# A change to a kernel

A Trainium2 kernel in Tile. Each change is traced through the code before it is run; then its result is given, and at the end why.

## The inputs

From the reference program:

~~~python
D_MODEL = 1024
BATCH = 1
SEQ = 256
DEPTH = 2
CHUNK = 64
Q_BLOCK = 128
HEAD_DIM = 64
FOX_HEADS = 8
FOX_DIM = FOX_HEADS * HEAD_DIM
GLA_HEADS = 4
GLA_DK = 64
GLA_DV = 128
GLA_QK = GLA_HEADS * GLA_DK
GLA_V = GLA_HEADS * GLA_DV
GLA_RANK = 16
GLA_TAU = 16.0
MIX_WIDTH = FOX_DIM + GLA_V
IN_COLS = 3 * FOX_DIM + FOX_HEADS + 2 * GLA_QK + 2 * GLA_V + GLA_RANK
S5_GROUP = 16
S5_GROUPS = D_MODEL // S5_GROUP
S5_STATE = 64
D_FF = 2816
N_EXPERTS = 8
TOP_K = 2
EXPERT_FF = 2816
N_EVEN = (DEPTH + 1) // 2
N_ODD = DEPTH // 2
EPS = 1e-6
DEPTH_2 = 1
CTX_LEN = 256
GRID_W = 64
N_MOD = 6
DA_HEADS = 8
DA_QK = 64
DA_V = 2 * DA_QK
DA_QK_COLS = DA_HEADS * 2 * DA_QK
DA_WIDTH = DA_HEADS * DA_V
ROPE_THETA = 10000.0
ROPE_FREQS = DA_QK // 4
RW_HEADS = 16
RW_HEAD = 64
RW_WIDTH = RW_HEADS * RW_HEAD
RW_W_LORA = 64
RW_A_LORA = 64
RW_G_LORA = 128
RW_SHIFT_CH = 3 * RW_WIDTH + RW_W_LORA + RW_A_LORA + RW_G_LORA
RW_LN_EPS = 64e-5
L2_EPS = 1e-12
N_BRANCH = 2
PEER_HEADS = 8
def setup_inputs(seed=0):
    out = dict(first_inputs(seed))
    for name, value in second_inputs(seed + 1).items():
        if name != "x":
            out[name + "_2"] = value
    return out
def setup_inputs(seed=0):
    import zlib
    import numpy as np
    out = dict(_drawn_inputs(seed))
    spreads = {}
    factors = {'e_gla_b2': 7.483,
     'e_gla_norm': 3.203,
     'o_norm_mix': 4.398,
     'o_mod_mix_b': 3.004,
     'o_lam_re': 64.0,
     'o_b_re': 2.898,
     'o_c_im': 2.9,
     'b_mod_2': 2.897,
     'norm1_g_2': 4.469,
     'q_norm_g_2': 8.0,
     'k_norm_g_2': 8.0,
     'diff_out_g_2': 39.144,
     'rw_w_up_2': 22.558,
     'rw_a_up_2': 4.417,
     'rw_ln_g_2': 55.464,
     'rw_ln_b_2': 64.0,
     'norm2_g_2': 23.744,
     'diff_lambda_2': 2.7,
     'rw_k_a_2': 2.767}
    for name, (base, spread) in spreads.items():
        noise = np.random.default_rng([zlib.crc32(name.encode()), seed]).standard_normal(out[name].shape)
        drawn = base * np.exp(spread * noise) if base else spread * noise
        out[name] = jnp.asarray(drawn.astype(out[name].dtype))
    for name, factor in factors.items():
        out[name] = (out[name] * factor).astype(out[name].dtype)
    return out
~~~

## The kernel

This version passes the check below. Parts that the changes do not touch are left out, as marked.

~~~python
import math
from contextlib import ExitStack
import numpy as np
import concourse.bass as bass
import concourse.tile as tile
from concourse import mybir
F32, F32R = mybir.dt.float32, mybir.dt.float32r
U32 = mybir.dt.uint32
I32 = mybir.dt.int32
AF = mybir.ActivationFunctionType
OP = mybir.AluOpType
AX = mybir.AxisListType
PSUM, DRAM = bass.MemoryType.PSUM, bass.MemoryType.DRAM
T = 256
D = 1024
KT = 8
EPS = 1e-6
NEG = -1.0e30
# ... lines 19 to 24 stand in the diff
    for _n in (4, 2, 1):
        while _u >= _n:
            PARTS.append((_r, _s, 32 * _n))
            _s += 32 * _n
            _u -= _n
TURN = [(r, g) for a, b in ((0, 5), (0, 6)) for i in range(3) for r, g in ((a, i + 3 * (b - 5)), (b, 2 * i), (b, 2 * i + 1))]
TURN += [(r, g) for g in range(6) for r in (1, 7)] + [(r, g) for r in (2, 3, 4) for g in range(6)]
def cols(v):
    v = np.asarray(v, np.float32).reshape(-1)
    return np.ascontiguousarray(v.reshape(-1, 128).T)
def xlay(x):
    return np.ascontiguousarray(x.T.reshape(-1, 128, x.shape[0]).transpose(1, 0, 2))
def wlay(w, g=256):
    k, n = w.shape
    return np.ascontiguousarray(w.reshape(k // 128, 128, n // g, g).transpose(2, 1, 0, 3))
def host(inp):
    g = {k: np.asarray(v) for k, v in inp.items()}
    A = {}
    pv = {}
    A["x"] = xlay(g["x"][0])
    eye = np.eye(128, dtype=np.float32)
    A["ident"] = eye
    s = np.arange(128)
    A["cmask"] = np.where(s[None, :] <= s[:, None], 0.0, NEG).astype(np.float32)
    oh = np.zeros((128, 8 * 128), np.float32)
    for h in range(8):
        oh[32 + h, h * 128:(h + 1) * 128] = 1.0
    A["onehot8"] = oh[32:40]
    lm = np.zeros((128, 8, 128), np.uint32)
    for i, L in enumerate((64, 32, 16, 8, 4, 2, 1)):
        blk = s // (2 * L)
        up = (s // L) % 2
        lm[:, i, :] = (blk[:, None] == blk[None, :]) & (up[:, None] == 0) & (up[None, :] == 1)
    lm[:, 7, :] = np.eye(128)
    A["lmask"] = lm
    mw = np.concatenate([wlay(g[n][0]) for n in ("e_mod_mix_w", "e_mod_ffn_w", "o_mod_mix_w", "o_mod_ffn_w", "w_mod_2")])
    A["mods"] = mw.reshape(18, 4, 128, 4, 2, 256).transpose(0, 3, 2, 1, 4, 5)
    pv["modb"] = np.concatenate([cols(g[n]) for n in ("e_mod_mix_b", "e_mod_ffn_b", "o_mod_mix_b", "o_mod_ffn_b", "b_mod_2")], 1)
    pv["c"] = cols(g["c"])
    pv["c2"] = cols(g["c_2"])
    pv["cctx"] = cols(g["c_ctx_2"])
    for n in ("e_norm_mix", "e_norm_ffn", "o_norm_mix", "o_norm_ffn", "final_norm", "norm1_g_2", "norm2_g_2"):
        pv[n] = cols(g[n])
    w = g["e_w_in"][0]
    fq, fk, fv, ff, gq, gk, gv, gg, glr = np.split(w, np.cumsum([512, 512, 512, 8, 256, 256, 512, 512]), axis=1)
    small = np.zeros((1024, 64), np.float32)
    small[:, 0:16] = glr
    small[:, 32:40] = ff
    A["e_small"] = wlay(small, 64)[0]
    A["e_in"] = wlay(np.concatenate([fq, fk, fv, gq, gk, gv, gg], axis=1))
    fb = np.zeros((128, 1), np.float32)
    fb[32:40, 0] = g["e_fox_fb"][0]
    pv["fox_fb"] = fb
    A["gla_w2"] = g["e_gla_w2"][0]
    pv["gla_b2"] = cols(g["e_gla_b2"])
    pv["gla_norm"] = cols(g["e_gla_norm"])
    A["e_o"] = wlay(g["e_w_o"][0])
    A["e_gu"] = np.concatenate([wlay(g["e_ffn_gate"][0], 128), wlay(g["e_ffn_up"][0], 128)], axis=3)
    A["e_dn"] = g["e_ffn_down"][0].reshape(11, 2, 128, 1024).transpose(0, 2, 1, 3)
    A["s5_in"] = wlay(g["o_w_in"][0])
    A["s5_glu"] = wlay(g["o_w_glu"][0])
    A["s5_o"] = wlay(g["o_w_o"][0])
    def stl(v):
        return np.ascontiguousarray(v.reshape(32, 128).T)
    lr, li = g["o_lam_re"][0], g["o_lam_im"][0]
    ldt = g["o_log_dt"][0]
    pv["s5_lr"], pv["s5_li"] = stl(lr), stl(li)
    pv["s5_dt"] = stl(np.repeat(ldt[:, None], 64, axis=1))
    pv["s5_dtc"] = np.repeat(ldt, 16).reshape(8, 128).T
    pv["d_skip"] = cols(g["o_d_skip"])
    def chl(v):
        return np.repeat(v.reshape(8, 8, 64), 16, axis=1).transpose(1, 0, 2)
    A["s5_lamc"] = np.stack([chl(lr), chl(li)], axis=1)
    A["s5_bc"] = np.stack([g[n][0].transpose(0, 2, 1).reshape(8, 128, 64).transpose(1, 0, 2) for n in ("o_b_re", "o_b_im")], axis=1)
    A["s5_bs"] = np.stack([g[n][0].reshape(32, 128, 16).transpose(1, 0, 2) for n in ("o_b_re", "o_b_im")], axis=1)
    A["s5_cs"] = np.stack([g[n][0].transpose(0, 2, 1).reshape(32, 128, 16).transpose(1, 0, 2) for n in ("o_c_re", "o_c_im")], axis=1)
    pv["par16"] = np.stack([(s // 16) % 2 == 0, (s // 16) % 2 == 1], axis=1).astype(np.float32)
    pv["par64"] = np.stack([s < 64, s >= 64], axis=1).astype(np.float32)
# ... lines 103 to 107 left out
    pv["caps"] = np.tile(np.array([32 * u for u in UNITS], np.float32), (128, 1))
    pv["offs"] = np.tile(np.array([32 * sum(UNITS[:r]) for r in range(8)], np.float32), (128, 1))
    pv["tiebrk"] = np.tile(7.0 - np.arange(8, dtype=np.float32), (128, 1))
    pv["rowslot"] = np.stack([s0 + s % n for _, s0, n in PARTS], axis=1).astype(np.float32)
    A["iotas"] = np.tile(np.arange(NSLOT, dtype=np.float32), (128, 1))
# ... lines 113 to 164 left out
    off, parts, o = {}, [], 0
    for n, v in pv.items():
        off[n] = (o, v.shape[1])
        o += v.shape[1]
        parts.append(v)
    A["pv"] = np.concatenate(parts, axis=1)
# ... lines 171 to 176 left out
class Slots:
    def __init__(self, parts, cols=slice(None)):
        self.parts, self.cols = parts, cols
        self.each = parts[0].hi.shape[1]
    def __getitem__(self, i):
        if isinstance(i[1], slice):
            return Slots(self.parts, i[2])
        c = i[2] if len(i) > 2 else self.cols
        return self.parts[i[1] // self.each][:, i[1] % self.each, c]
class K:
    def __init__(self, ctx, tc, A, off, out, stop=None):
        self.ctx, self.tc, self.nc, self.A, self.off, self.out, self.stop = ctx, tc, tc.nc, A, off, out, stop
        self.P = ctx.enter_context(tc.tile_pool(name="persist", bufs=1))
# ... lines 190 to 195 left out
        return self.ps[bank or self.bank].tile([128, 512], F32, tag="b", name=f"{name}{self.n}")
    def banks(self, c, **n):
        self.ps = {b: c.enter_context(self.tc.tile_pool(name=f"psum_{b}{self.n}", bufs=k, space=PSUM)) for b, k in n.items()}
        self.bank = next(iter(n))
        self.nt = c.enter_context(self.tc.tile_pool(name=f"norm{self.n}", bufs=1, side="right"))
    def wslot(self, src, shape=(128, 8, 256)):
        self.n += 1
        t = self.W.tile([128, 2048], F32, tag="w", name=f"w{self.n}")
        size = int(np.prod(shape[1:]))
        v = t[:, :size]
        if len(shape) == 3:
            v = v.rearrange("p (a b) -> p a b", a=shape[1])
        self.nc.sync.dma_start(v, src)
        return v
    def const(self, name, shape, dt=F32):
        t = self.P.tile(list(shape), dt, name="c_" + name)
# ... lines 212 to 216 left out
    def setup(self):
        nc, P = self.nc, self.P
        self.pv = self.const("pv", [128, sum(n for _, n in self.off.values())])
# ... lines 220 to 229 left out
        self.mod = P.tile([128, 144], F32, name="mod")
        self.modc = P.tile([128, 48], F32, name="modc")
    def conds(self, p):
        nc = self.nc
        sc = p.tile([128, 24], F32, name="silu_c")
        o = self.off["c"][0]
        nc.scalar.activation(sc, self.pv[:, o:o + 24], AF.Silu)
        self.c1 = p.tile([128, KT, 32], F32, name="c1")
        nc.vector.tensor_copy(self.c1, sc[:, 0:8].rearrange("p (k o) -> p k o", o=1).to_broadcast([128, KT, 32]))
        self.c2 = p.tile([128, KT, 32], F32, name="c2")
        nc.vector.tensor_copy(self.c2[:, :, 0:16], sc[:, 8:16].rearrange("p (k o) -> p k o", o=1).to_broadcast([128, KT, 16]))
        nc.vector.tensor_copy(self.c2[:, :, 16:32], sc[:, 16:24].rearrange("p (k o) -> p k o", o=1).to_broadcast([128, KT, 16]))
    def mods(self, g0, g1, later=True):
        nc = self.nc
        ob = self.off["modb"][0]
        for g in range(g0, g1):
            second = g >= 12
            c = self.c2 if second else self.c1
            ps = self.psum("mod")
# ... lines 249 to 262 left out
            nc.vector.tensor_add(self.mod[:, 8 * g:8 * g + 8].rearrange("p (j i) -> p j i", i=2), v[:, :, :, 0], b)
# ... lines 264 to 269 left out
    def modscale(self, norm, scale, name):
        t = self.P.tile([128, KT], F32, tag="modscale", name=name, bufs=2)
        self.nc.vector.scalar_tensor_tensor(t, scale, 1.0, self.pvec(norm), op0=OP.add, op1=OP.mult)
        return t
    def rstd(self, ps, n=T, scale=1.0, eps=None, name="rs"):
# ... lines 275 to 278 left out
        nc.scalar.activation(t[:, :n], ps, AF.Sqrt, bias=self.eps if eps is None else eps, scale=scale)
        nc.vector.reciprocal(t[:, :n], t[:, :n])
        return t[:, :n]
    def norm(self, x, scale, shift, out, gain=None, eps=None):
# ... lines 283 to 285 left out
        ps = self.psum("ms")
        for k in range(KT):
            sq = self.nt.tile([128, T], F32, tag="sq", name=f"sq{n}_{k}", bufs=4)
            nc.scalar.activation(sq, x[:, k], AF.Square, scale=1.0 if gain is None else gain[:, k:k + 1])
            nc.tensor.matmul(ps[:, :T], self.ones_d, sq, start=k == 0, stop=k == KT - 1)
        r = self.rstd(ps[:, :T], eps=eps)
        for k in range(KT):
# ... lines 293 to 295 left out
            if shift is None:
                nc.scalar.activation(o, t, AF.Copy, scale=scale[:, k:k + 1])
            else:
                nc.scalar.activation(o, t, AF.Identity, scale=scale[:, k:k + 1], bias=shift[:, k:k + 1])
            if isinstance(out, Pair):
                self.split(o, out[:, k])
        return out
    def pair(self, p, shape, name, tags=(None, None), **kw):
        return Pair(*(p.tile(shape, F32R, name=name + n, **({"tag": t} if t else {}), **kw) for n, t in zip("hl", tags)))
    def mm(self, ps, w, h, start, stop, **kw):
        mm = self.nc.tensor.matmul
        if isinstance(h, Pair):
            mm(ps, w.hi, h.hi, start=start, stop=False, **kw)
            mm(ps, w.hi, h.lo, start=False, stop=False, **kw)
            mm(ps, w.lo, h.hi, start=False, stop=stop, **kw)
        elif isinstance(w, Pair):
            mm(ps, w.hi, h, start=start, stop=False, **kw)
            mm(ps, w.lo, h, start=False, stop=stop, **kw)
        else:
            mm(ps, w, h, start=start, stop=stop, **kw)
    def wT(self, ps, w, h, kt=KT):
        for k in range(kt):
            self.mm(ps, w[:, k], h[:, k], k == 0, k == kt - 1)
    def split(self, x, out, eng=None):
        self.nc.scalar.copy(out.hi, x)
        (eng or self.nc.vector).tensor_sub(out.lo, x, out.hi)
        return out
    def split_k(self, x, out):
        for k in range(x.shape[1]):
            self.split(x[:, k], out[:, k])
        return out
    def wpair(self, src, eng=None):
        _, a, b = src.shape
        n, m = min(a, self.load // b), min(a, 512 // b)
        parts = []
        for i in range(0, a, n):
# ... lines 332 to 334 left out
            for j in range(0, n, m):
                o = self.pair(self.Wh, [128, m, b], f"w{self.n}{j}", ("wh", "wl"))
                parts.append(self.split(w[:, j:j + m], o, eng))
        return Slots(parts)
# ... lines 339 to 348 left out
    def logsig(self, pool, z, name):
        nc = self.nc
        a = pool.tile(list(z.shape), F32, tag="lsa_" + name, name="lsa_" + name)
        return a
    def layer0_mix(self):
        nc, tc, A = self.nc, self.tc, self.A
        self.mods(0, 2, False)
        mod = self.mod
        sc = self.modscale("e_norm_mix", mod[:, 8:16], "sc0")
        with ExitStack() as c:
# ... lines 359 to 367 left out
            h = self.norm(self.x, sc, mod[:, 0:8], self.pair(p, [128, KT, T], "h0"))
# ... lines 369 to 374 left out
            nc.scalar.activation(lg[r, 0], ps[r, :T], AF.Identity, bias=self.pvec("fox_fb")[r])
# ... lines 376 to 379 left out
            nc.scalar.activation(lg[r, 1], lg[r, 1], AF.Ln, bias=1.0)
# ... lines 381 to 386 left out
            for m in range(2):
                pg = self.psum("la")
                nc.tensor.matmul(pg[:, :T], w2[:, 128 * m:128 * m + 128], glr, start=True, stop=True)
                nc.scalar.activation(la[:, m], pg[:, :T], AF.Identity, bias=self.pvec("gla_b2", m))
            nc.vector.scalar_tensor_tensor(t0, la, -1.0, la, op0=OP.mult, op1=OP.min)
            nc.scalar.activation(t0, t0, AF.Exp)
            nc.scalar.activation(t0, t0, AF.Ln, bias=1.0)
# ... lines 394 to 400 left out
            for s in range(2):
                ws = self.wpair(ein[s])
                for m in range(2):
                    ps = self.psum("fq")
                    self.wT(ps[:, :T], ws[:, :, 128 * m:128 * m + 128], h)
                    nc.scalar.activation(fq[:, 2 * s + m], ps[:, :T], AF.Copy, scale=0.125)
# ... lines 407 to 426 left out
            for m in range(2):
                ps = self.psum("gq")
                self.wT(ps[:, :T], ws[:, :, 128 * m:128 * m + 128], h)
                nc.scalar.activation(gq[:, m], ps[:, :T], AF.Copy, scale=0.125)
# ... lines 431 to 445 left out
            mix = self.split_k(mix, self.pair(p, [128, KT, T], "mix"))
            self.resid(mix, A["e_o"], mod[:, 16:24])
    def tokmajor(self, out, h, srcs):
        for s, src in enumerate(srcs):
            ws = self.wpair(src)
            for t in range(2):
                ps = self.psum("tm")
                for k in range(KT):
                    self.mm(ps[:, :256], h[:, k, 128 * t:128 * t + 128], ws[:, k, :], k == 0, k == KT - 1)
                self.nc.vector.tensor_copy(out[:, t, 256 * s:256 * s + 256], ps[:, :256])
    def fox_head(self, tp, hd, fq, fk, fv, lg, oneh, cmask, mix):
        nc = self.nc
        hp, o = hd // 2, 64 * (hd % 2)
        pt = self.psum("pT")
        for qt in range(2):
# ... lines 461 to 463 left out
            nc.tensor.matmul(s[:, :nk], fq[o:o + 64, hp, q0:q0 + 128], fk[o:o + 64, hp, :nk], start=True, stop=False)
# ... lines 465 to 469 left out
            nc.scalar.activation(e[:, :nk], s[:, :nk], AF.Exp, bias=nm[:, 0:1], accum_out=nm[:, 1:2])
# ... lines 471 to 480 left out
        nc.scalar.copy(mix[o:o + 64, hp, :], po[o:o + 64, :256])
    def gla(self, p, tp, gq, gk, gv, gg, b, lmask, mix):
# ... lines 483 to 525 left out
        for hp in range(2):
            ps = self.psum("go")
            for j in range(2):
                hd = 2 * hp + j
                v0, v1 = (gv[:, t, 128 * hd:128 * hd + 128] for t in range(2))
                nc.tensor.matmul(ps[:, 256 * j:256 * j + 128], v0, ad[:, j, hp], start=True, stop=True)
                nc.tensor.matmul(ps[:, 256 * j + 128:256 * j + 256], v0, ao[:, j, hp], start=True, stop=False)
                nc.tensor.matmul(ps[:, 256 * j + 128:256 * j + 256], v1, ad[:, j, 2 + hp], start=False, stop=True)
            nc.vector.tensor_copy(o_[:, 2 * hp:2 * hp + 2], ps.rearrange("p (h t) -> p h t", h=2))
            nc.scalar.activation(sq[:, 2 * hp:2 * hp + 2], o_[:, 2 * hp:2 * hp + 2], AF.Square)
            pm = self.psum("gm")
            nc.tensor.matmul(pm, ones_v, sq[:, 2 * hp:2 * hp + 2], start=True, stop=True)
            r = self.rstd(pm, 512)
            nc.vector.tensor_mul(o_[:, 2 * hp:2 * hp + 2], o_[:, 2 * hp:2 * hp + 2], r.rearrange("p (h t) -> p h t", h=2))
            nc.vector.scalar_tensor_tensor(mix[:, 4 + 2 * hp:6 + 2 * hp], o_[:, 2 * hp:2 * hp + 2], self.pvec("gla_norm", 0),
                                           gg[:, 2 * hp:2 * hp + 2], op0=OP.mult, op1=OP.mult)
    def layer0_ffn(self):
        nc, tc, A, mod = self.nc, self.tc, self.A, self.mod
        sc = self.modscale("e_norm_ffn", mod[:, 32:40], "sc1")
        with ExitStack() as c:
            p = c.enter_context(tc.tile_pool(name="ffn", bufs=1))
            tp = c.enter_context(tc.tile_pool(name="ffnt", bufs=2))
            h = self.norm(self.x, sc, mod[:, 24:32], self.pair(p, [128, KT, T], "h1"))
# ... lines 549 to 551 left out
            for f2 in range(FT // 2):
# ... lines 553 to 555 left out
                g = self.split_k(g, self.pair(tp, [128, 2, T], f"gp{f2}", ("gh", "gl")))
                ws = self.wpair(A["e_dn"][f2].rearrange("p a (b c) -> p (a b) c", b=2))
                for a in range(2):
                    for m in range(KT):
                        self.mm(accs[m // 2][:, T * (m % 2):T * (m % 2) + T], ws[:, 2 * a + m // 4, 128 * (m % 4):128 * (m % 4) + 128], g[:, a],
# ... lines 561 to 564 left out
            assert next(tables, None) is None
            for m in range(KT):
                nc.vector.scalar_tensor_tensor(self.x[:, m], accs[m // 2][:, T * (m % 2):T * (m % 2) + T], mod[:, 40 + m:41 + m], self.x[:, m],
                                               op0=OP.mult, op1=OP.add)
    def swiglu(self, tp, ws, h, out):
        nc = self.nc
        self.n += 1
        ps = self.psum("gu")
# ... lines 573 to 577 left out
    def s5_a(self, p, lr, li, dt, n, name):
# ... lines 579 to 593 left out
        nc.scalar.activation(co, t1, AF.Sin, bias=self.halfpi)
# ... lines 595 to 617 left out
    def s5_tables(self, p):
# ... lines 619 to 628 left out
        with tc.tile_pool(name="s5pre", bufs=1) as q:
# ... lines 630 to 651 left out
        with tc.tile_pool(name="s5pre2", bufs=1) as q:
# ... lines 653 to 694 left out
            tb = self.s5t
# ... lines 696 to 699 left out
            v.memset(tb[:, :, 0, 0:1], 1.0)
            v.memset(tb[:, :, 1, 0:1], 0.0)
            tmp = q.tile([128, 32, 64], F32, tag="big", name="tmp64")
            for i in range(7):
                n = 1 << i
                self.cmul(nc.gpsimd if i > 4 else v, tb[:, :, 0, n:2 * n], tb[:, :, 1, n:2 * n], tb[:, :, 0, 0:n], tb[:, :, 1, 0:n],
# ... lines 706 to 708 left out
    def layer1_mix(self):
        nc, tc, A, mod = self.nc, self.tc, self.A, self.mod
        v = nc.vector
        sc = self.modscale("o_norm_mix", mod[:, 56:64], "sc2")
        with ExitStack() as c:
            p = c.enter_context(tc.tile_pool(name="s5", bufs=1))
            tp = c.enter_context(tc.tile_pool(name="s5t", bufs=2))
            h = self.norm(self.x, sc, mod[:, 48:56], self.pair(p, [128, KT, T], "h2", ("hh", "hl")))
# ... lines 717 to 727 left out
            for t8 in range(8):
                py = self.psum("y")
                nc.tensor.matmul(py[:, :128], self.s5k[:, t8], u2[:, t8, 0], start=True, stop=False, skip_group_check=True)
                for hb in range(2):
# ... lines 732 to 741 left out
                    for r in range(2):
                        tb = self.s5t[:, i0 + r]
# ... lines 744 to 747 left out
                        v.tensor_mul(p1, tb, ev[:, 0:1].to_broadcast([128, 2, 128]))
                        v.tensor_mul(p2, tb, ev[:, 1:2].to_broadcast([128, 2, 128]))
# ... lines 750 to 755 left out
                        v.tensor_mul(p1, tb, z[:, 0:1].to_broadcast([128, 2, 128]))
                        nc.gpsimd.tensor_mul(p2, tb, z[:, 1:2].to_broadcast([128, 2, 128]))
# ... lines 758 to 772 left out
            yg = self.pair(p, [128, KT, T], "yg", ("u", "yl"))
            yh = self.split_k(y, self.pair(p, [128, KT, T], "yp", ("hh", "hl")))
            for s in range(4):
                ws = self.wpair(A["s5_glu"][s])
                for m in range(2):
# ... lines 778 to 782 left out
                    self.split(sg, yg[:, 2 * s + m])
            nc.scalar.activation(tp.tile([128, 1], F32, name="table"), sg[:, 0:1], AF.Sqrt, bias=self.eps, scale=0.0)
            self.resid(yg, A["s5_o"], mod[:, 64:72], then=self.route_begin())
    def route_begin(self):
        nc, v, mod = self.nc, self.nc.vector, self.mod
        sc = self.moe_sc = self.modscale("o_norm_ffn", mod[:, 80:88], "sc3")
        rt = self.pvec("router").rearrange("p (k e) -> p k e", k=8)
        rw = self.P.tile([128, KT, 8], F32, name="rw")
        v.tensor_mul(rw, rt, sc.rearrange("p (k o) -> p k o", o=1).to_broadcast([128, KT, 8]))
        ps = self.psum("rc")
        for k in range(KT):
            nc.tensor.matmul(ps[:, :8], mod[:, 72 + k:73 + k].to_broadcast([128, 128]), rt[:, k], start=k == 0, stop=k == KT - 1)
        rc = self.P.tile([128, 8], F32, name="rc")
        v.tensor_copy(rc, ps[:, :8])
        ps = self.psum("lg")
# ... lines 798 to 800 left out
        def part(k):
# ... lines 802 to 805 left out
            sqs.append(sq)
# ... lines 807 to 813 left out
    def route(self, p, q, sc, sh, ht):
# ... lines 815 to 818 left out
        slot = q.tile([128, 2, 2, 8], F32, name="slot")
        tok = p.tile([128, 2, 4], F32, name="tok")
        io = self.pvec("iota8")
        xf = q.tile([128, 2, 16], F32, name="xf")
        ps, xt, rc = self.routed
        lg2 = ps[:, :32].rearrange("p (t e) -> p t e", t=2)
        rs = q.tile([128, 2, 1], F32, name="rst")
        nc.scalar.activation(rs, lg2[:, :, 8:9], AF.Sqrt, bias=self.eps)
# ... lines 827 to 831 left out
            v.scalar_tensor_tensor(lg, lg2[:, t, :8], rs[:, t], rc, op0=OP.mult, op1=OP.add)
            v.max(out=mx[:, t], in_=lg)
            v.max_index(out=ix[:, t], in_max=mx[:, t], in_values=lg)
        v.tensor_copy(xf[:, :, 0:2], ix[:, :, 0:2])
        for t in range(2):
            v.tensor_tensor(sel[:, t], io.rearrange("p (o e) -> p o e", o=1).to_broadcast([128, 2, 8]),
                            xf[:, t, 0:2].rearrange("p (c o) -> p c o", o=1).to_broadcast([128, 2, 8]), op=OP.is_equal)
        both = q.tile([128, 2, 8], F32, name="both")
        v.tensor_add(both, sel[:, :, 0], sel[:, :, 1])
        pos = self.psum("pos")
        num = self.psum("num")
        nc.tensor.matmul(num[:, :8], self.ones[:, :128], both[:, 0], start=True, stop=False)
        nc.tensor.matmul(num[:, :8], self.ones[:, :128], both[:, 1], start=False, stop=True)
        nc.tensor.matmul(pos[:, 0:8], self.before, both[:, 0], start=True, stop=True)
        nc.tensor.matmul(pos[:, 8:16], self.before, both[:, 1], start=True, stop=False)
        nc.tensor.matmul(pos[:, 8:16], self.ones[:, :128], both[:, 0], start=False, stop=True)
        key = q.tile([128, 8], F32, name="key")
        v.scalar_tensor_tensor(key, num[:, :8], 8.0, self.pvec("tiebrk"), op0=OP.mult, op1=OP.add)
        def row(a):
            return a.rearrange("p (o e) -> p o e", o=1).to_broadcast([128, 8, 8])
        def col(a):
            return a.rearrange("p (e o) -> p e o", o=1).to_broadcast([128, 8, 8])
        w8 = q.tile([128, 8, 8], F32, name="w8")
        r8 = q.tile([128, 5, 8], F32, name="r8")
        rank, perm, base, cap = (r8[:, i] for i in range(4))
        v.tensor_tensor(w8, row(key), col(key), op=OP.is_gt)
        v.tensor_reduce(rank, w8, axis=AX.X, op=OP.add)
        v.tensor_tensor(w8, row(rank), col(io), op=OP.is_equal)
        v.tensor_mul(w8, w8, row(io))
        order = p.tile([128, 16], I32, name="order")
        v.tensor_reduce(perm, w8, axis=AX.X, op=OP.add)
        v.tensor_copy(order[:, 0:8], perm)
        w9 = q.tile([128, 8, 8], F32, name="w9")
        v.tensor_tensor(w9, row(io), col(rank), op=OP.is_equal)
        v.tensor_mul(w8, w9, row(self.pvec("offs")))
        v.tensor_reduce(base, w8, axis=AX.X, op=OP.add)
        v.tensor_mul(w8, w9, row(self.pvec("caps")))
        v.tensor_reduce(cap, w8, axis=AX.X, op=OP.add)
        v.tensor_tensor(cap, num[:, :8], cap, op=OP.is_gt)
        v.tensor_reduce(r8[:, 4, 0:1], cap, axis=AX.X, op=OP.max)
        v.tensor_copy(order[:, 8:9], r8[:, 4, 0:1])
        for t in range(2):
            v.tensor_tensor(both[:, t], pos[:, 8 * t:8 * t + 8], base, op=OP.add)
            v.tensor_mul(slot[:, t], sel[:, t], both[:, t:t + 1].to_broadcast([128, 2, 8]))
        v.tensor_reduce(tok[:, :, 0:2], slot, axis=AX.X, op=OP.add)
        for t in range(2):
            for j in range(2):
                xp = xt[t][j]
                o = ht[:, t, 512 * j:512 * j + 512]
                hn = q.tile([128, 512], F32, name=f"hn{t}{j}")
                nc.scalar.activation(hn, xp, AF.Copy, scale=rs[:, t])
                self.split(hn, o, nc.gpsimd)
        for t in range(2):
            x, o = xf[:, t], sel[:, t]
            v.tensor_sub(x[:, 8:9], mx[:, t, 1:2], mx[:, t, 0:1])
            nc.scalar.activation(x[:, 8:9], x[:, 8:9], AF.Exp)
            v.tensor_scalar(x[:, 9:10], x[:, 8:9], 1.0, None, op0=OP.add)
            v.reciprocal(tok[:, t, 2:3], x[:, 9:10])
            v.tensor_mul(tok[:, t, 3:4], x[:, 8:9], tok[:, t, 2:3])
            lg = q.tile([128, 8], F32, name=f"lgg{t}")
            v.tensor_scalar(lg, o[:, 0], tok[:, t, 2:3], None, op0=OP.mult)
            v.scalar_tensor_tensor(gates[:, t], o[:, 1], tok[:, t, 3:4], lg, op0=OP.mult, op1=OP.add)
        return gates, tok, order
    def layer1_moe(self, cb):
        nc, tc, A, mod = self.nc, self.tc, self.A, self.mod
        v = nc.vector
        sc = self.moe_sc
        with ExitStack() as c:
            p = c.enter_context(tc.tile_pool(name="moe", bufs=1))
# ... lines 901 to 907 stand in the diff
                    q = c2.enter_context(tc.tile_pool(name="moer", bufs=1))
                    self.before = q.tile([128, 128], F32, name="before")
                    nc.sync.dma_start(self.before, A["before"])
                    iot = q.tile([128, NSLOT], F32, name="iotas")
                    nc.sync.dma_start(iot, A["iotas"])
                    ht = self.pair(q, [128, 2, D], "ht")
                    gates, tok, order = self.route(p, q, sc, mod[:, 72:80], ht)
                    oh = q.tile([128, 2, NSLOT], F32R, name="oh")
# ... lines 916 to 932 stand in the diff
                            nc.tensor.matmul(ps[:, 128 * t:128 * t + 128], tok[:, t, i:i + 1].to_broadcast([128, 128]), self.ident, start=True, stop=True)
                        nc.scalar.copy(tb[:, i], ps[:, :T])
                    cb.close()
                    self.banks(cb, b=8)
# ... lines 937 to 950 stand in the diff
            self.n += 1
            nc.tensor.transpose(ps[:, 256:256 + rows], sg[:rows], self.ident[:rows, :rows])
            gt = tp.tile([128, 128], F32, tag="gt", name=f"mgt{self.n}")
            v.tensor_copy(gt[:, :rows], ps[:, 256:256 + rows])
            yield
            for hf in range(2):
# ... lines 957 to 962 stand in the diff
                self.n += 1
                cw = tp.tile([128, 2, T], F32, tag="cw", name=f"mcw{self.n}", bufs=1)
                gs = tp.tile([128, 1], F32, tag="gs", name=f"mgs{self.n}")
                rs = self.pvec("rowslot", PARTS.index((r, s0, n)))
                for j in range(2):
                    v.scalar_tensor_tensor(cw[:, j], tb[:, j], rs, tb[:, 2 + j], op0=OP.is_equal, op1=OP.mult)
                v.tensor_reduce(gs, cw, axis=AX.XY, op=OP.add)
                cb = tp.tile([128, T], F32R, tag="cb", name=f"mcb{self.n}")
                v.tensor_scalar(cw[:, 0], tb[:, 0], rs, None, op0=OP.is_equal)
                v.scalar_tensor_tensor(cb, tb[:, 1], rs, cw[:, 0], op0=OP.is_equal, op1=OP.add)
                y = tp.tile([128, D], F32, tag="y", name=f"my{self.n}")
                nc.scalar.activation(y[:, :512], ya[0], AF.Copy, scale=gs)
                v.tensor_scalar(y[:, 512:], ya[1], gs, None, op0=OP.mult)
                ys.append((self.split(y, self.pair(tp, [128, D], f"myp{self.n}", ("yh", "yl"))), cb))
            yield
            yield
            for m2 in range(4):
                ps = self.psum("mc")
                for j in range(2):
                    m = 2 * m2 + j
                    for i, (y, cb) in enumerate(ys):
                        self.mm(ps[:, T * j:T * j + T], y[:, 128 * m:128 * m + 128], cb, i == 0, i == len(ys) - 1)
                op(acc[:, 2 * m2:2 * m2 + 2], *([acc[:, 2 * m2:2 * m2 + 2]] if op == v.tensor_add else []), ps.rearrange("p (j t) -> p j t", j=2))
                yield
        late, tail = iter(()), iter(())
        live, regs = {}, {}
        acc_op = v.tensor_copy
        for r, g0 in TURN:
            parts = [q for q in PARTS if q[0] == r]
            if g0 == 0:
                regs[r] = nc.sync.value_load(order[0:1, r:r + 1], min_val=0, max_val=7)
                live[r] = [[self.psum("ya"), self.psum("yb")] for _ in parts]
            g0 *= 4
            nf = min(4, FT - g0)
            gu, dn = [], []
            for i in range(nf):
# ... lines 999 to 1005 stand in the diff
                    dn += [w[:, 0], w[:, 1]]
            for (_, s0, n), ya in zip(parts, live[r]):
                nt = min(128 // n, nf)
                for f0 in range(0, nf, nt):
                    self.n += 1
                    rows = n * nt
                    ps = self.psum("mg")
                    for k in range(KT):
                        if k == KT // 2:
# ... lines 1015 to 1021 stand in the diff
                    next(late, None)
                    late = second(ps, sg, rows, n, nt, ya, dn[f0:f0 + nt], g0 + f0)
            if g0 + nf == FT:
                for _ in late:
                    pass
                for _ in tail:
                    pass
                tail = combine(parts, live.pop(r), acc_op)
                acc_op = v.tensor_add
        for _ in tail:
            pass
    def moe_general(self, sc, gates, acc):
        nc, tc, A = self.nc, self.tc, self.A
        v = nc.vector
        v.memset(acc, 0.0)
        with tc.tile_pool(name="mgenh", bufs=1) as p:
            h = self.norm(self.x, sc, self.mod[:, 72:80], p.tile([128, KT, T], F32, name="h3"))
            self.moe_each(h, gates, acc)
    def moe_each(self, h, gates, acc):
        nc, tc, A = self.nc, self.tc, self.A
        v = nc.vector
        with tc.For_i(0, 8, 1) as e, tc.tile_pool(name="mgenw", bufs=4) as self.W, tc.tile_pool(name="mgen", bufs=1) as p, tc.tile_pool(name="mgent", bufs=2) as tp:
            gc = p.tile([128, 2, 1], F32, name="gcol")
            v.tensor_copy(gc, gates[:, :, bass.ds(e, 1)])
            ps = self.psum("gb")
            for t in range(2):
                nc.tensor.matmul(ps[:, 128 * t:128 * t + 128], gc[:, t].to_broadcast([128, 128]), self.ident, start=True, stop=True)
            gb = p.tile([128, T], F32, name="gball")
            v.tensor_copy(gb, ps[:, :T])
            g = p.tile([128, FT, T], F32, name="ggen")
            for f in range(FT):
                self.n += 1
                ws = self.wslot(A["m_gu"][bass.ds(e, 1), f].rearrange("a p k c -> p (a k) c"))
                self.swiglu(tp, ws, h, g[:, f])
                v.tensor_mul(g[:, f], g[:, f], gb)
            accs = [self.psum("ga") for _ in range(4)]
            for f2 in range(FT // 2):
                ws = self.wslot(A["m_dn"][bass.ds(e, 1), f2].rearrange("a p k c -> p (a k) c"), (128, 2, 1024))
                for a in range(2):
                    for m in range(KT):
                        nc.tensor.matmul(accs[m // 2][:, T * (m % 2):T * (m % 2) + T], ws[:, a, 128 * m:128 * m + 128], g[:, 2 * f2 + a],
                                         start=f2 + a == 0 and m % 2 == 0, stop=f2 == FT // 2 - 1 and a == 1, skip_group_check=True)
            for i in range(4):
                v.tensor_add(acc[:, 2 * i:2 * i + 2], acc[:, 2 * i:2 * i + 2], accs[i].rearrange("p (j t) -> p j t", j=2))
    def ctx_norm(self, p):
        scx = self.modscale("norm1_g_2", self.modc[:, 8:16], "sc5")
        h = p.tile([128, KT, T], F32, name="ctx")
        self.nc.sync.dma_start(h, self.A["ctx"])
        self.norm(h, scx, self.modc[:, 0:8], h)
        self.hc = self.dram.tile([128, KT, T], F32, name="hc")
        self.nc.sync.dma_start(self.hc, h)
    def layer2_mix(self):
        nc, tc, A, mod = self.nc, self.tc, self.A, self.mod
        m2 = mod[:, 96:144]
        with ExitStack() as c:
            p = c.enter_context(tc.tile_pool(name="l2", bufs=1))
            self.bd = p.tile([128, 128], F32, name="bd")
            nc.sync.dma_start(self.bd, A["bd64"])
            h2 = self.pair(p, [128, KT, 2 * T], "h2")
            with ExitStack() as c2:
                self.banks(c2, b=8)
                t = c2.enter_context(tc.tile_pool(name="ctx", bufs=1))
                ctx = t.tile([128, KT, T], F32, name="ctx")
                nc.sync.dma_start(ctx, self.hc)
                for k in range(KT):
                    self.split(ctx[:, k], h2[:, k, :T], nc.gpsimd)
                gf = self.pvec("final_norm")
                gs = t.tile([128, 3, KT], F32, name="gains")
                nc.vector.tensor_mul(gs[:, 0], gf, gf)
                nc.scalar.activation(gs[:, 0], gs[:, 0], AF.Sqrt, bias=self.eps)
# ... lines 1092 to 1102 left out
            with ExitStack() as c2:
                self.banks(c2, a=2, i=1, r=2, d=2, k=1)
                self.W = c2.enter_context(tc.tile_pool(name="weights2", bufs=2))
                self.load = 512
                self.Wh = c2.enter_context(tc.tile_pool(name="weights2h", bufs=4))
                self.bank = "a"
                self.rwkv_setup(c2, h2)
                self.diff_setup(c2)
# ... lines 1111 to 1127 left out
                def gates(i):
                    for t in (2 * i, 2 * i + 1) if i >= 0 else ():
# ... lines 1130 to 1132 left out
                        nc.scalar.activation(sg, ps[:, :T], AF.Tanh, scale=0.5)
# ... lines 1134 to 1136 left out
            with ExitStack() as c2:
                self.banks(c2, b=8)
                nc.sync.dma_start(self.x, xd)
                self.W = c2.enter_context(tc.tile_pool(name="weights3", bufs=6))
                self.Wh = c2.enter_context(tc.tile_pool(name="weights3h", bufs=10))
                self.load = 1024
                self.merge(c2, sz, oa, ob, m2[:, 16:24])
# ... lines 1144 to 1160 left out
        ps = self.psum("lam")
# ... lines 1162 to 1165 left out
    def diff_qk(self, w, h, n, gain, rot, out):
        nc = self.nc
        v_ = nc.vector
        tp = self.dt
        u = self.n
        ps = self.psum("qk")
# ... lines 1172 to 1176 left out
        r = self.rstd(pn[:, :n], n, scale=1.0 / 64)
# ... lines 1178 to 1184 left out
    def diff_head(self, hd, h2, oa):
        nc, A = self.nc, self.A
        v_ = nc.vector
        tp = self.dt
# ... lines 1189 to 1194 left out
        ps = self.psum("v")
# ... lines 1196 to 1198 left out
        ps = self.psum("v")
# ... lines 1200 to 1204 left out
        for qt in range(2):
            st = tp.tile([128, 8], F32, tag="st", name=f"dst{hd}{qt}", bufs=2)
            es = []
            for m in range(2):
# ... lines 1209 to 1213 left out
                nc.scalar.activation(e, ps, AF.Exp, bias=st[:, m:m + 1], accum_out=st[:, 2 + m:3 + m])
                es.append(e)
# ... lines 1216 to 1224 left out
            pTs.append(pT)
# ... lines 1226 to 1233 left out
        r = self.rstd(pn[:, :T], scale=1.0 / 128)
# ... lines 1235 to 1237 left out
    def shift(self, ps, j, out):
# ... lines 1239 to 1241 left out
        nc.scalar.activation(out, ps, AF.Copy, scale=w[1])
        nc.vector.scalar_tensor_tensor(out[:, :, 1:], ps[:, :, :T - 1], w[0], out[:, :, 1:], op0=OP.mult, op1=OP.add)
        nc.vector.scalar_tensor_tensor(out[:, :, :T - 1], ps[:, :, 1:], w[2], out[:, :, :T - 1], op0=OP.mult, op1=OP.add)
    def rwkv_setup(self, c, h2):
# ... lines 1246 to 1249 left out
        def cst(name, shape):
            t = p.tile(shape, F32, name="r_" + name)
# ... lines 1252 to 1271 left out
        ps = self.psum("lw")
# ... lines 1273 to 1276 left out
        ps = self.psum("gd")
        self.wT(ps[:, :T], self.w2(49), h2[:, :, T:])
        self.shift(ps[:, None, :T], 25, self.sgd)
        nc.scalar.activation(self.sgd, self.sgd, AF.Tanh, scale=0.5)
        v_.tensor_scalar(self.sgd, self.sgd, 0.5, 0.5, op0=OP.mult, op1=OP.add)
    def rw_scores(self, i, h2):
# ... lines 1283 to 1285 left out
        p, tp = self.rp, self.rt
# ... lines 1287 to 1296 left out
        def decays(d):
# ... lines 1298 to 1303 left out
            nc.scalar.activation(sg, pw, AF.Tanh, bias=self.hb[:, 8 * d + i:8 * d + i + 1], scale=0.5)
            nc.scalar.activation(a, pa, AF.Tanh, bias=self.hb[:, 16 + 8 * d + i:17 + 8 * d + i], scale=0.5)
# ... lines 1306 to 1311 left out
            nc.scalar.activation(sg, sg, AF.Exp, scale=-c0)
            nc.scalar.activation(E3, Pi[:, T:], AF.Exp, scale=-c0)
            ends = Pi.rearrange("p (s c t) -> p s c t", s=2, t=64)
            for o in range(2):
                rr = slice(64 * o, 64 * o + 64)
                nc.scalar.activation(WC[rr, d, o].rearrange("p (s c) -> p s c", s=2), (ends[:, :, ::-1, 0] if d else ends[:, :, :, 63])[rr], AF.Exp, scale=-c0)
            nc.scalar.activation(Pi, Pi, AF.Exp, scale=c0)
# ... lines 1319 to 1325 left out
        ps = self.psum("kn")
# ... lines 1327 to 1335 left out
        for d in range(2):
# ... lines 1337 to 1339 left out
            def fl(x, s=None):
                x = x.rearrange("p (s t) -> p s t", t=T) if len(x.shape) == 2 else x
# ... lines 1342 to 1365 left out
            for c2 in range(2):
                ps = self.psum("mc")
                for c in range(2):
                    nc.tensor.matmul(ps[:, 256 * c:256 * c + 256], BK[:, 4 + 2 * c2 + c].rearrange("p a t -> p (a t)"), zz[:, 1:3, 2 * c2 + c], start=True, stop=True)
                pv = ps.rearrange("p (c m o t) -> p m c o t", c=2, m=2, o=2)
                for m, dst in enumerate((MA[:, d, :, 4 + 2 * c2:6 + 2 * c2], MR[:, d, :, 2 * c2:2 * c2 + 2])):
# ... lines 1372 to 1380 left out
        ps = self.psum("bo")
# ... lines 1382 to 1384 left out
        ps = self.psum("gu")
# ... lines 1386 to 1388 left out
    def rw_chain(self, i, st, TT, ob):
# ... lines 1390 to 1392 left out
        p, tp = self.rp, self.rt
# ... lines 1394 to 1397 left out
        for c in range(8):
# ... lines 1399 to 1421 left out
            nc.scalar.activation(UV[0:64], ps[:64, :256].rearrange("p (d x) -> p d x", d=2), AF.Copy, scale=-1.0)
# ... lines 1423 to 1447 left out
        ps = self.psum("mu")
# ... lines 1449 to 1451 left out
        ps = self.psum("var")
        nc.tensor.matmul(ps[:, :T], self.bd, yt[:, 1], start=True, stop=True)
        rs = self.rstd(ps[:, :T], eps=self.lneps[:, 0:1], scale=1.0 / 64)
# ... lines 1455 to 1459 left out
    def rw_inverse(self, i, M):
# ... lines 1461 to 1467 left out
        ps = self.psum("ga")
# ... lines 1469 to 1489 left out
        for g in range(4):
            ps = self.psum("tb")
# ... lines 1492 to 1495 left out
        ps = self.psum("tc")
# ... lines 1497 to 1503 left out
        nc.scalar.activation(T0, pv, AF.Copy, scale=ev[:64])
        v_.tensor_scalar(T2[:, :, 16:32], pv[:32], od[:32], None, op0=OP.mult)
        ps = self.psum("p1")
# ... lines 1507 to 1510 left out
        nc.scalar.activation(P1[hb], ps[:64].rearrange("p (i t) -> p i t", i=32), AF.Copy, scale=od[:64])
# ... lines 1512 to 1515 left out
        ps = self.psum("p3")
# ... lines 1517 to 1519 left out
        for h in range(2):
            nc.scalar.activation(TT[half[h], :, 32 * h + 16:32 * h + 32][0:16], ps[32 * h:32 * h + 16].rearrange("p (i t) -> p i t", i=32), AF.Copy, scale=-1.0)
# ... lines 1522 to 1532 left out
    def merge(self, c, sz, oa, ob, gate):
        nc, tc, A = self.nc, self.tc, self.A
        p = c.enter_context(tc.tile_pool(name="mg", bufs=1))
        tp = c.enter_context(tc.tile_pool(name="mgt", bufs=2))
# ... lines 1537 to 1541 left out
        for b, src in enumerate((oa, ob)):
            br.append(self.pair(p, [128, KT, T], f"br{b}"))
            for k in range(0, KT, 2):
                t = tp.tile([128, 2, T], F32, tag="brr", name=f"brr{b}{k}")
                nc.sync.dma_start(t, src[:, k:k + 2])
                self.split(t, br[b][:, k:k + 2])
# ... lines 1548 to 1559 left out
        self.resid(self.split_k(m, self.pair(p, [128, KT, T], "mp")), A["w_out"], gate)
    def peer(self):
        nc, tc, A, mod = self.nc, self.tc, self.A, self.mod
        v_ = nc.vector
        m2 = mod[:, 96:144]
        sc = self.modscale("norm2_g_2", m2[:, 32:40], "sc6")
        HF = 64
        with ExitStack() as c:
# ... lines 1568 to 1571 left out
            h = self.norm(self.x, sc, m2[:, 24:32], self.pair(p, [128, KT, T], "h6"))
# ... lines 1573 to 1582 left out
            with ExitStack() as c2:
                self.W = c2.enter_context(tc.tile_pool(name="weights4", bufs=4))
                self.Wh = c2.enter_context(tc.tile_pool(name="weights4h", bufs=8))
                for hd in self.peer_route(c2, h, idx, iota):
# ... lines 1587 to 1594 left out
            with ExitStack() as c2:
                tp = c2.enter_context(tc.tile_pool(name="pet", bufs=3))
                self.bank = "a"
                def hots(t4, pool):
# ... lines 1599 to 1602 left out
                    for t in range(4):
# ... lines 1604 to 1607 left out
                        else:
                            nc.scalar.activation(o[:, 0, t], o[:, 0, t], AF.Copy, scale=w)
# ... lines 1610 to 1627 left out
            acc = [self.psum("acc") for _ in range(4)]
            def gated(i):
# ... lines 1630 to 1635 left out
                return self.split(a, self.pair(tp, [128, 2, T], f"ap{i}", ("ah", "al")))
            nxt = gated(0)
            for i in range(0, 128, 2):
                a, nxt = nxt, gated(i + 2) if i < 126 else None
                for j in range(2):
                    vs = self.wpair(A["v"][i + j].rearrange("p (a d) -> p a d", a=2))
                    for m in range(KT):
                        self.mm(acc[m // 2][:, T * (m % 2):T * (m % 2) + T], vs[:, m // 4, 128 * (m % 4):128 * (m % 4) + 128], a[:, j],
# ... lines 1644 to 1646 left out
            for m in range(KT):
                v_.scalar_tensor_tensor(xr[:, m], acc[m // 2][:, T * (m % 2):T * (m % 2) + T], m2[:, 40 + m:41 + m], xr[:, m], op0=OP.mult, op1=OP.add)
                nc.sync.dma_start(self.out[:, m], xr[:, m])
    def peer_route(self, c, h, idx, iota):
# ... lines 1651 to 1653 left out
        tp = c.enter_context(tc.tile_pool(name="prt", bufs=2))
# ... lines 1655 to 1660 left out
        for hd in range(8):
# ... lines 1662 to 1668 left out
            for t in range(2):
# ... lines 1670 to 1691 left out
                nc.scalar.activation(ts_, ts_, AF.Exp, bias=st[:, 0:1], accum_out=st[:, 1:2])
# ... lines 1693 to 1755 left out
def kernel(**inputs):
# ... lines 1757 to 1760 left out
    A = {n: nc.dram_tensor(n, a.shape, mybir.dt.from_np(a.dtype), kind="ExternalInput").ap() for n, a in arrays.items()}
# ... lines 1762 to 1767 left out
~~~

## The check

Each version is built for the chip and then run in the instruction-level simulator with its race detector on. The run must end, and the outputs must be finite and agree with the reference within bounds. A version can fail by a data race, a semaphore race, a deadlock, NaN or inf, wrong values, a read of memory that it has not written, or a refusal by the build. The simulator fills memory that was never written with NaN and refuses most reads of bytes that still belong to an earlier tile. Tile gives a tile its slot at its first write; tiles of one tag take their slots in the order in which the code first writes them, while other ready work may be reordered; a deadlock over slots is found when the kernel is built.

## Change 1, to the kernel above

~~~diff
--- before.py
+++ after.py
@@ -19,6 +19,8 @@
 FT = 22
 UNITS = (6, 4, 3, 3, 3, 2, 2, 2)
 NSLOT = 32 * sum(UNITS)
+FULL = 2
+NFULL = 32 * sum(UNITS[:FULL])
 PARTS = []
 for _r in range(8):
     _s, _u = 32 * sum(UNITS[:_r]), UNITS[_r]
@@ -901,7 +903,8 @@
             acc = p.tile([128, KT, T], F32, name="acc")
             with ExitStack() as c1:
                 b = c1.enter_context(tc.tile_pool(name="moeb", bufs=1))
-                xs = b.tile([128, KT, NSLOT], F32, name="xs")
+                xs = b.tile([128, KT, NSLOT - NFULL], F32, name="xs")
+                xp = self.pair(b, [128, KT, NFULL], "xp")
                 tb = b.tile([128, 4, T], F32, name="tb")
                 wp = c1.enter_context(tc.tile_pool(name="moew", bufs=self.moe_bufs))
                 with ExitStack() as c2:
@@ -916,17 +919,18 @@
                     for t in range(2):
                         v.tensor_scalar(oh[:, t], iot, tok[:, t, 0:1], None, op0=OP.is_equal)
                         v.scalar_tensor_tensor(oh[:, t], iot, tok[:, t, 1:2], oh[:, t], op0=OP.is_equal, op1=OP.add)
-                    step = NSLOT // -(-NSLOT // 512)
-                    assert NSLOT % step == 0
-                    for s0 in range(0, NSLOT, step):
+                    for s0, step in ((0, NFULL), (NFULL, NSLOT - NFULL)):
                         for k in range(KT):
                             ps = self.psum("xs")
                             for t in range(2):
                                 self.mm(ps[:, :step], ht[:, t, 128 * k:128 * k + 128], oh[:, t, s0:s0 + step], t == 0, t == 1)
+                            o = xs[:, k] if s0 else q.tile([128, step], F32, tag="xfull", name=f"xf{k}", bufs=2)
                             if k % 2:
-                                nc.scalar.activation(xs[:, k, s0:s0 + step], ps[:, :step], AF.Identity, scale=sc[:, k:k + 1], bias=mod[:, 72 + k:73 + k])
+                                nc.scalar.activation(o, ps[:, :step], AF.Identity, scale=sc[:, k:k + 1], bias=mod[:, 72 + k:73 + k])
                             else:
-                                v.tensor_scalar(xs[:, k, s0:s0 + step], ps[:, :step], sc[:, k:k + 1], mod[:, 72 + k:73 + k], op0=OP.mult, op1=OP.add)
+                                v.tensor_scalar(o, ps[:, :step], sc[:, k:k + 1], mod[:, 72 + k:73 + k], op0=OP.mult, op1=OP.add)
+                            if s0 == 0:
+                                self.split(o, xp[:, k])
                     for i in range(4):
                         ps = self.psum("tb")
                         for t in range(2):
@@ -937,14 +941,15 @@
                     self.ctx_norm(p)
                 with ExitStack() as c2:
                     tp = c2.enter_context(tc.tile_pool(name="moet", bufs=2))
-                    self.experts(wp, tp, xs, tb, order, acc)
+                    hp = c2.enter_context(tc.tile_pool(name="moeh", bufs=7))
+                    self.experts(wp, tp, hp, xs, xp, tb, order, acc)
             flag = nc.values_load(order[0:1, 8:9], min_val=0, max_val=1)
             with tc.If(flag > 0):
                 self.moe_general(sc, gates, acc)
             for m in range(KT):
                 v.scalar_tensor_tensor(self.x[:, m], acc[:, m], mod[:, 88 + m:89 + m], self.x[:, m], op0=OP.mult, op1=OP.add)
-    moe_bufs = 13
-    def experts(self, wp, tp, xs, tb, order, acc):
+    moe_bufs = 9
+    def experts(self, wp, tp, hp, xs, xp, tb, order, acc):
         nc, A = self.nc, self.A
         v = nc.vector
         def second(ps, sg, rows, n, nt, ya, dn, f):
@@ -957,6 +962,13 @@
                 for c in range(nt):
                     nc.tensor.matmul(ya[hf][n * c:n * c + n, :], gt[:, n * c:n * c + n], dn[c][:, 512 * hf:512 * hf + 512],
                                      start=f == 0, stop=f + c + 128 // n >= FT)
+        def halves(w, n):
+            m = 512 // n
+            parts = []
+            for i in range(0, w.shape[1], m):
+                self.n += 1
+                parts.append(self.split(w[:, i:i + m], self.pair(hp, [128, m, n], f"mh{self.n}", ("mh", "ml"))))
+            return Slots(parts)
         def combine(parts, live, op):
             ys = []
             for (r, s0, n), ya in zip(parts, live):
@@ -999,7 +1011,7 @@
                 self.n += 1
                 w = wp.tile([128, KT, 256], F32, tag="w", name=f"mg{self.n}")
                 nc.sync.dma_start(w, A["m_gu"][bass.ds(regs[r], 1), g0 + i].rearrange("a p k c -> p (a k) c"))
-                gu.append(w)
+                gu.append(halves(w, 256) if r < FULL else w)
                 if i % 2:
                     w = wp.tile([128, 2, D], F32, tag="w", name=f"md{self.n}")
                     nc.sync.dma_start(w, A["m_dn"][bass.ds(regs[r], 1), (g0 + i) // 2].rearrange("a p k c -> p (a k) c"))
@@ -1015,7 +1027,8 @@
                             next(late, None)
                             next(tail, None)
                         for c in range(nt):
-                            nc.tensor.matmul(ps[n * c:n * c + n, :256], xs[:, k, s0:s0 + n], gu[f0 + c][:, k], start=k == 0, stop=k == KT - 1)
+                            x = xp[:, k, s0:s0 + n] if r < FULL else xs[:, k, s0 - NFULL:s0 - NFULL + n]
+                            self.mm(ps[n * c:n * c + n, :256], x, gu[f0 + c][:, k], k == 0, k == KT - 1)
                     sg = tp.tile([128, 128], F32, tag="sg", name=f"msg{self.n}")
                     nc.scalar.activation(sg[:rows], ps[:rows, :128], AF.Silu)
                     v.tensor_mul(sg[:rows], sg[:rows], ps[:rows, 128:256])
~~~

### Trace

1. The diff, in order.
 - Constants: `FULL = 2`, `NFULL = 32 * sum(UNITS[:FULL])`.
 - Pool `moeb`: `xs` shrinks to `[128, KT, NSLOT - NFULL]`, and a new F32R pair `xp` of `[128, KT, NFULL]` appears.
 - Gather: the equal steps become `((0, NFULL), (NFULL, NSLOT - NFULL))`. A temporary with tag `xfull` (2 slots, pool `q`) is split into `xp`.
 - A new pool `moeh` with `bufs=7`, passed as `hp`. `moe_bufs` goes from 13 to 9.
 - `experts`: a new helper `halves`, with tags `mh` and `ml`. `gu.append(halves(w, 256) if r < FULL else w)`.
 - Gate/up matmul: it goes through `self.mm`, with `xp` for ranks 0 and 1 and `xs` at shifted columns for the rest.

2. Constants. `UNITS` sums to 25, so `NSLOT` is 800. `NFULL` is 32*10 = 320 and the rest is 480. Ranks 0 and 1 own slots 0–191 and 192–319; rank 2 starts at 320. For `r >= 2`, `s0 - NFULL` runs from 0, and the last rank's slice ends at 480. Every index stays inside its tensor.

3. Gather trips. Does either step outgrow a PSUM bank? 320 and 480 fp32 columns both fit in 512. With `s0 = 0`, `k = 0`, VectorE writes `o` as a `[128, 320]` temporary; with `k = 1`, ScalarE writes it. `self.split(o, xp[:, k])` then writes hi by a ScalarE copy and lo by a VectorE subtraction. The temporary's two slots turn over because each one's readers are these two instructions and come before any later trip. With `s0 = 320`, `o = xs[:, k]` is all 480 columns. All of `xs`, `xp.hi` and `xp.lo` is written before `experts` reads it.

4. Operands. `halves(w, 256)` has `m = 512 // 256 = 2` and walks `i = 0, 2, 4, 6`, giving four pairs of `[128, 2, 256]`. In `Slots`, `each` is 2. `gu[f0 + c][:, k]` takes `i[1] = k`, an integer, and returns `parts[k // 2][:, k % 2, :]`, a `Pair`. At `k = 7` that is part 3, column 1, which is in range. `self.mm` then sees `h` as a `Pair` and issues hi·hi, hi·lo and lo·hi with `start` only on the first and `stop` only on the last. All operands are F32R in SBUF, and the output is 256 fp32 columns in one bank. For `n = 64`, the two `c` values write partitions 0–63 and 64–127. The Trainium skill (PSUM page) says `first_mm` clears bits per bank and 32-partition quadrant, so these groups keep apart. For `r >= 2`, `w` and `h` are plain F32 and one matmul is issued. This place closes.

5. Space. `xs` plus `xp` grows from 25600 to 15360 + 20480 = 35840 bytes. `wp` falls by 4*8192 = 32768. `hp` adds 2 tags * 7 * 2048 = 28672. During the experts the net is +6144 bytes against the old experts phase. The routing phase shrinks, because `hp` is not open there. The persistent total is partly in lines left out, so no absolute sum can be formed.

6. Slots of `mh`. How many does one turn need at once? The first turn is `TURN[0] = (0, 0)`: `g0 = 0`, `nf = min(4, 22) = 4`. The loop `for i in range(nf)` calls `halves` four times before any gate/up matmul of this turn. That writes 16 `mh` tiles and 16 `ml` tiles. Number them: `gu[0]` has 1–4, `gu[1]` 5–8, `gu[2]` 9–12, `gu[3]` 13–16. The pool has 7 slots per tag. Tile 8 therefore needs one of tiles 1–7 to be released. The source `w` is no obstacle: a `wp` slot is released after its splits.

7. More tiles than slots is not a deadlock by itself, since the splits sit on ScalarE and VectorE and matmuls on TensorE may be ordered ahead. The question is whether the release of an early tile can come before tile 8 is needed. Rank 0 has `_u = 6`: `PARTS` gets a 128-slot part and then, with 2 units left, a 64-slot part. Both parts read every `gu`. The loop `for (_, s0, n), ya in zip(parts, live[r])` is outermost, so the PSUM tiles named `mg` are:
 - part 0, `nt = min(128 // 128, 4) = 1`: mg1 reads `gu[0]`, mg2 `gu[1]`, mg3 `gu[2]`, mg4 `gu[3]`;
 - part 1, `nt = min(128 // 64, 4) = 2`: mg5 reads `gu[0]` and `gu[1]`, mg6 reads `gu[2]` and `gu[3]`.

 Tile 1 is read at `k = 0, 1` by mg1 and by mg5. A tile is released only after all its accessors, so tile 1 stays held until mg5's matmuls have run.

8. Could the scheduler bring mg5 forward? With only `gu[0]` and `gu[1]` in play, mg5 at `k = 0, 1` needs tiles 1 and 5, both inside the first seven, so the weights alone would allow it. The PSUM tag decides. `psum` allocates every bank of a pool with `tag="b"`, and tiles of one tag are first written in code order. mg5's first write therefore follows the first writes of mg2, mg3 and mg4. The first write of mg3 is its `k = 0` matmul, whose moving operand is tile 9; that of mg4 reads tile 13.

9. The cycle, in numbers. Tiles 1–7 take the seven `mh` slots. mg1 can finish with tiles 1–4, and mg2 can run `k = 0..5` with tiles 5–7. mg2 at `k = 6` needs tile 8, and mg3 at `k = 0` needs tile 9. Tile 8 waits for any release among tiles 1–7.
 - Tiles 1–4 also have mg5 as a reader.
 - Tiles 5–7 also have mg5 as a reader, through `c = 1`.

 So no tile is released before mg5. mg5 cannot first write before mg3 has, mg3 needs tile 9, and tile 9 needs a release. The chain closes on itself, with no instruction outside it able to free an `mh` slot. Lines left out do not touch `hp`, which is used only in `halves`.

10. Remaining place: rank 1 has `_u = 4`, one 128-slot part, so its `gu[0]` tiles would be released after one `mg` and seven slots could turn over in order. The fault belongs to rank 0 and its two parts, at the very first turn.

11. Weighing. Gather, indices, operand types and accumulation flags close. The space total is open but depends on no printed overflow. The `mh` cycle is certain on every schedule, since 16 tiles must be written for four `mg` tiles before the second part makes its first read, and only seven slots exist. The forecast is that the build finds a deadlock over slots of `moeh` in the turn `(0, 0)`.

Verdict before the run: it deadlocks (chance of passing: 3 in 100).

### Result

The version deadlocked.

~~~text
DeadlockException: Deadlock detected!
Tile mg506_8223 (needed by I-8224, InstDMACopy from kernel.py::1013) is waiting for a slot of tag 'w' of pool 'moew' (bufs=9); all of that tag's slots are held by md473_7921, md483_7959, md504_8219, mg469_7903, mg474_7923, mg479_7941, mg503_8215, mg504_8217, mg505_8221.
Tile mh473h_7917 (needed by I-7919, InstTensorCopy from kernel.py::322) is waiting for a slot of tag 'mh' of pool 'moeh' (bufs=7); all of that tag's slots are held by mh465h_7887, mh466h_7891, mh467h_7895, mh468h_7899, mh470h_7905, mh471h_7909, mh472h_7913.
Tile mcw822_10635 (needed by I-10637, InstTensorScalarPtr from kernel.py::980) is waiting for a slot of tag 'cw' of pool 'moet' (bufs=1); all of that tag's slots are held by mcw784_10402.
Tile mgs784_10403 (needed by I-10406, InstTensorReduce from kernel.py::981) is waiting for a slot of tag 'gs' of pool 'moet' (bufs=2); all of that tag's slots are held by mgs657_9327, mgs783_10388.
If the tiles on a line above must be live at the same time, raise bufs= for their tag or give some of them another tag.
  line 1776, in kernel: with tile.TileContext(nc, schedule_with_timeline_sim=True) as tc:
~~~

## Trying a fix

Steps 7 to 9 found it. The held `mh465h` to `mh468h` and `mh470h` to `mh472h` are tiles 1 to 7, and the waiting `mh473h` is tile 8. Splitting afresh for each `mg` group removes part 1's claim on part 0's tiles, without another slot in `moeh`.

~~~diff
--- before.py
+++ after.py
@@ -1012,5 +1012,5 @@
                 w = wp.tile([128, KT, 256], F32, tag="w", name=f"mg{self.n}")
                 nc.sync.dma_start(w, A["m_gu"][bass.ds(regs[r], 1), g0 + i].rearrange("a p k c -> p (a k) c"))
-                gu.append(halves(w, 256) if r < FULL else w)
+                gu.append(w)
                 if i % 2:
                     w = wp.tile([128, 2, D], F32, tag="w", name=f"md{self.n}")
@@ -1022,4 +1022,5 @@
                     self.n += 1
                     rows = n * nt
+                    gs = [halves(w, 256) if r < FULL else w for w in gu[f0:f0 + nt]]
                     ps = self.psum("mg")
                     for k in range(KT):
@@ -1029,5 +1030,5 @@
                         for c in range(nt):
                             x = xp[:, k, s0:s0 + n] if r < FULL else xs[:, k, s0 - NFULL:s0 - NFULL + n]
-                            self.mm(ps[n * c:n * c + n, :256], x, gu[f0 + c][:, k], k == 0, k == KT - 1)
+                            self.mm(ps[n * c:n * c + n, :256], x, gs[c][:, k], k == 0, k == KT - 1)
                     sg = tp.tile([128, 128], F32, tag="sg", name=f"msg{self.n}")
                     nc.scalar.activation(sg[:rows], ps[:rows, :128], AF.Silu)
~~~

A group with `nt` of 1 needs four tiles per tag. With `nt` of 2 it needs eight, but tiles 1 and 5 fall free after `k = 1` and tile 8 is first read at `k = 6`, so seven slots suffice. Rank 0's raw weights now stay until part 1 splits them: six `moew` tiles in a turn plus at most two late `dn` tiles, against nine. Pool sizes are unchanged. Chance of passing: 83 in 100.

The patched version was refused by the build.

~~~text
DOES NOT COMPILE: (Matmult: I-8124)Source Kernel "kernel:"File "kernel.py",line 310 [INTERNAL_ERROR] [NCC_IXCG864] ISA check failed
 6# 0x000055F8E614759B in bin/walrus_driver
[cut]
~~~

### A second try, on top of the first

The slot deadlock is gone and the build now refuses something it hid. The message (cut) names a matmul at line 310, `mm(ps, w.hi, h.hi, start=start, stop=False, **kw)`, which the change reached through `self.mm` and `xp`. The printed float32r use new in kind is rank 0's 64-slot part: `ps[n * c:n * c + n, :256]` at `c = 1` starts at partition 64. The Trainium skill (PSUM page) says float32r matmuls force `col_grp` to 0xf, all four column groups, while an output at partition 64 is a column tile. So that output is very likely the refused one. The repair here keeps the pairs, begins at partition 0 and leaves the second unit in rows 64 to 127, as `second` expects. A 128-slot window shifted by `n * c` does that, each `c` in its own 256 columns, under one `start`.

~~~diff
--- before.py
+++ after.py
@@ -1029,9 +1029,13 @@
                             next(tail, None)
                         for c in range(nt):
-                            x = xp[:, k, s0:s0 + n] if r < FULL else xs[:, k, s0 - NFULL:s0 - NFULL + n]
-                            self.mm(ps[n * c:n * c + n, :256], x, gs[c][:, k], k == 0, k == KT - 1)
+                            if r < FULL:
+                                self.mm(ps[:, 256 * c:256 * c + 256], xp[:, k, s0 - n * c:s0 - n * c + 128], gs[c][:, k], k == 0 and c == 0, k == KT - 1, skip_group_check=True)
+                            else:
+                                self.mm(ps[n * c:n * c + n, :256], xs[:, k, s0 - NFULL:s0 - NFULL + n], gs[c][:, k], k == 0, k == KT - 1)
                     sg = tp.tile([128, 128], F32, tag="sg", name=f"msg{self.n}")
-                    nc.scalar.activation(sg[:rows], ps[:rows, :128], AF.Silu)
-                    v.tensor_mul(sg[:rows], sg[:rows], ps[:rows, 128:256])
+                    for c, m in ([(c, n) for c in range(nt)] if r < FULL else [(0, rows)]):
+                        u = slice(n * c, n * c + m)
+                        nc.scalar.activation(sg[u], ps[u, 256 * c:256 * c + 128], AF.Silu)
+                        v.tensor_mul(sg[u], sg[u], ps[u, 256 * c + 128:256 * c + 256])
                     next(late, None)
                     late = second(ps, sg, rows, n, nt, ya, dn[f0:f0 + nt], g0 + f0)
~~~

Every pair matmul here now has 128 stationary columns and starts at partition 0. The windows are slots 128 to 255 and 64 to 191, inside the 320 of `xp`; rows outside the part are finite and never read. One `start` clears the bank in all quadrants, so `c = 1` first overwrites its own columns. The transpose reuses columns 256 to 383 only after both reads. Pools and slot counts stay as they were; the risk left is another refusal or the bounds. Chance of passing: 85 in 100.

The patched version passed the check.

The run confirms that both faults are gone, though the patched version was not run on a chip, and that the pools fit. It does not isolate which operand was refused: the first 64-column form, at partition 0, was replaced as well. The patch cures both and keeps all pairs. It gives up splitting each rank 0 weight once, and column tiling in the gate and up matmuls of the 64-slot part, which now also fill rows never read. No other printed place needs mending.

## Why change 1 failed

For the deadlock, the deciding rule is first write in code order within a tag, stated under The check; the code supplies the reads. Before the change `gu` held plain weights: at most four `mg` and two `md` tiles per turn within 13 slots.

The refusal hidden behind it has its own likely rule: a float32r matmul takes all four column groups, so its output cannot start at partition 64. The Trainium skill (PSUM page) supplies the forcing, and the passing run, with every such output at partition 0, agrees. Before the change these operands were plain F32, whose column tiles the build accepts.

On a chip. The build stops while the instructions are being ordered, so no program exists and nothing reaches a chip.

The trace in hindsight. Steps 7 to 9 decided the first fault: the second part reads the same halves, and its PSUM tile must be first written after the two that read `gu[2]` and `gu[3]`.

Step 11 is false in "16 tiles must be written for four `mg` tiles before the second part makes its first read". By step 8, the fourth PSUM tile's first write needs tile 13, so the tag rule demands 13; seven slots still fail.

Step 4 closed too early with "This place closes", as did step 11 on operand types. Step 4 weighed accumulation bits at partitions 64–127 but not whether a float32r matmul may write there, and the build refused one of these matmuls.

Step 5's sums hold: +10240, −32768 and +28672 give +6144. Its absolute total rested on left-out lines; the patched version keeps the same pool sizes and fits. Step 10's claim that rank 1 alone would turn over was not run by itself.

To carry over. When a change stages weight halves in a pool for a whole turn, find the last reader of each tile across all parts, and count how many tiles of the tag must hold slots at once before that reader can run. If that count exceeds the tag's `bufs`, raise `bufs` where there is space, make the halves beside their reads, or give the later part another source. When operands become float32r, check also the partition at which each output starts.
